# A change to a kernel

A Trainium2 kernel in Tile. Each change is traced through the code before it is run; then its result is given, and at the end why.

## The inputs

From the reference program:

~~~python
D_MODEL = 1024
BATCH = 1
SEQ = 256
DEPTH = 2
N_META = 16
BLOCK = 128
MLA_HEADS = 4
Q_LORA = 256
KV_LORA = 256
QK_NOPE = 128
QK_ROPE = 64
QK_HEAD = QK_NOPE + QK_ROPE
V_HEAD = 128
MLA_WIDTH = MLA_HEADS * V_HEAD
RET_HEADS = 4
RET_HEAD = 128
RET_WIDTH = RET_HEADS * RET_HEAD
MIX_WIDTH = MLA_WIDTH + RET_WIDTH
IN_SIZES = (Q_LORA, KV_LORA, QK_ROPE, RET_WIDTH, RET_WIDTH, RET_WIDTH, RET_WIDTH)
N_IN = sum(IN_SIZES)
D_FF = -(-(8 * D_MODEL) // (3 * 256)) * 256
ROPE_BASE = 10000.0
EPS = 1e-6
NEG_INF = -1e30
GRID_W = 64
CTX_LEN = 256
N_MIXERS = 3
N_POOL_LAYERS = len(range(0, DEPTH, N_MIXERS))
N_DIFF_LAYERS = len(range(1, DEPTH, N_MIXERS))
N_NAT_LAYERS = len(range(2, DEPTH, N_MIXERS))
D_FF_2 = ((8 * D_MODEL // 3 + 255) // 256) * 256
N_MOD = 9
POOL_WINDOWS = (2, 4, 8, 16)
POOL_GROUPS = len(POOL_WINDOWS)
POOL_GW = D_MODEL // POOL_GROUPS
DIFF_HEADS = 8
DIFF_HD = D_MODEL // DIFF_HEADS // 2
NAT_HEADS = 16
NAT_HD = D_MODEL // NAT_HEADS
def setup_inputs(seed=0):
    out = dict(first_inputs(seed))
    for name, value in second_inputs(seed + 1).items():
        if name != "x":
            out[name + "_2"] = value
    return out
def setup_inputs(seed=0):
    import zlib
    import numpy as np
    out = dict(_drawn_inputs(seed))
    spreads = {}
    factors = {'q_a_norm_g': 4.433,
     'q_norm_g': 4.878,
     'k_norm_g': 4.316,
     'mla_out_norm_g': 3.22,
     'ret_norm_g': 5.916,
     'ret_norm_b': 5.604,
     'ffn_norm_g': 3.307,
     'ada_b_2': 6.915,
     'pool_scale_2': 23.113,
     'diff_lam_2': 6.103,
     'diff_subln_g_2': 200.0,
     'ctx_2': 3.047,
     'norm_g_2': 4.728,
     'ffn_w_in_2': 2.729,
     'ffn_w_out_2': 2.731}
    for name, (base, spread) in spreads.items():
        noise = np.random.default_rng([zlib.crc32(name.encode()), seed]).standard_normal(out[name].shape)
        drawn = base * np.exp(spread * noise) if base else spread * noise
        out[name] = __import__('jax').numpy.asarray(drawn.astype(out[name].dtype))
    for name, factor in factors.items():
        out[name] = (out[name] * factor).astype(out[name].dtype)
    return out
~~~

## The kernel

This version passes the check below. Parts that the changes do not touch are left out, as marked.

~~~python
import math
import numpy as np
import concourse.bass as bass
import concourse.bacc as bacc
import concourse.tile as tile
from concourse import mybir
from concourse.bass_utils import run_bass_kernel_spmd
F32 = mybir.dt.float32
F32R = mybir.dt.float32r
AF = mybir.ActivationFunctionType
ALU = mybir.AluOpType
AX = mybir.AxisListType.X
PSUM = bass.MemoryType.PSUM
P = 128
D = 1024
KT = D // P
META = 16
SEQ = 256
L1 = META + SEQ
NTOK = META + SEQ + 256
FF = 2816
FT = FF // P
THIRDS = ((0, 8), (8, 16), (16, 22))
EPS = 1e-6
NEG = -1e30
LAM_INIT = 0.8 - 0.6 * math.exp(-0.3 * 1)
ZT = dict(ckv=0, cq=2, kpe=4, rk=5, rq=9, rv=13, rg=17)
NZ = 21
GAINS = [
# ... lines 30 to 32 left out
GOFF = {}
# ... lines 34 to 37 left out
NG = _o
def build(tc, nc, a):
    with (
        tc.tile_pool(name="const", bufs=1) as cp,
        tc.tile_pool(name="wraw", bufs=4) as wraw,
        tc.tile_pool(name="whi", bufs=4) as whi,
        tc.tile_pool(name="wlo", bufs=4) as wlo,
        tc.tile_pool(name="adaw", bufs=3) as adaw,
        tc.tile_pool(name="small", bufs=2) as small,
        tc.tile_pool(name="pd", bufs=3, space=PSUM) as pd,
        tc.tile_pool(name="pa", bufs=3, space=PSUM) as pa,
        tc.tile_pool(name="pst", bufs=1, space=PSUM) as pstat,
        tc.tile_pool(name="pada", bufs=1, space=PSUM) as pada,
    ):
        def const(name, shape):
            t = cp.tile(list(shape), F32, name=name)
            nc.scalar.dma_start(t, a[name])
            return t
        R = cp.tile([P, KT, NTOK], F32, name="R")
        for k in range(KT):
            nc.sync.dma_start(R[:, k, 0:L1], a["tok"][:, k, 0:L1])
        G = const("gains", [P, NG])
        ones = cp.tile([P, P], F32, name="ones")
        nc.vector.memset(ones, 1.0)
        eps = cp.tile([P, 1], F32, name="eps")
        nc.vector.memset(eps, EPS)
        sel = cp.tile([P, 4, P], F32, name="sel")
# ... lines 65 to 67 left out
        half = cp.tile([P, 32], F32, name="half")
        nc.gpsimd.memset(half, 0.0)
        nc.gpsimd.memset(half[0:64, :], 1.0)
        ident = cp.tile([P, P], F32, name="ident")
        cmat = cp.tile([P, P], F32, name="cmat")
        csil = cp.tile([P, KT, 32], F32, name="cpad")
        lamt = cp.tile([P, 4, 64], F32, name="lam")
        eps192 = cp.tile([P, 1], F32, name="eps192")
        nc.vector.memset(eps192, 192.0 * EPS)
        warm = cp.tile([P, 1], F32, name="warm")
        def sqrt_table(src):
            nc.scalar.activation(warm, src, AF.Sqrt, scale=0.0, bias=eps)
        sqrt_table(eps)
        mod = [cp.tile([P, 72, 2], F32, name=f"mod{i}") for i in range(2)]
        def g(name, i, rows=slice(0, P)):
            c = GOFF[name] + i
            return G[rows, c:c + 1]
        def psd():
            return pd.tile([P, 512], F32, name="psd")
        def psa():
            return pa.tile([P, 512], F32, name="psa")
        def wload(src, cols=1024, eng=None):
            r = wraw.tile([P, 1024], F32, name="wr")
            nc.sync.dma_start(r[:, :cols], src)
            h = whi.tile([P, 1024], F32R, name="wh")
            lo = wlo.tile([P, 1024], F32R, name="wl")
            split(r[:, :cols], h[:, :cols], lo[:, :cols], eng)
            return h, lo
        def wtile(w, i):
            return w[0][:, i * P:(i + 1) * P], w[1][:, i * P:(i + 1) * P]
        def mm3(ps, terms):
            n = len(terms)
            for i, ((ah, al), (bh, bl)) in enumerate(terms):
                nc.tensor.matmul(ps, ah, bh, start=(i == 0), stop=False)
                nc.tensor.matmul(ps, ah, bl, start=False, stop=False)
                nc.tensor.matmul(ps, al, bh, start=False, stop=(i == n - 1))
        def split(src, h, lo, eng=None):
            nc.scalar.copy(h, src)
            (eng or nc.vector).tensor_tensor(out=lo, in0=src, in1=h, op=ALU.subtract)
        def stt(out, in0, scalar, in1, op0, op1):
            nc.vector.scalar_tensor_tensor(out=out, in0=in0, scalar=scalar, in1=in1, op0=op0, op1=op1)
        def tt(out, in0, in1, op):
            nc.vector.tensor_tensor(out=out, in0=in0, in1=in1, op=op)
        def act(out, in_, func, **kw):
            nc.scalar.activation(out, in_, func, **kw)
        def rstd_of(pool, src, n, scale, bias=None):
            sd = pool.tile([P, L1], F32, name="sd")
            act(sd[:, :n], src, AF.Sqrt, scale=scale, bias=eps if bias is None else bias)
            rs = pool.tile([P, L1], F32, name="rs")
            nc.vector.reciprocal(rs[:, :n], sd[:, :n])
            return rs
        def norm_rstd(pool, c0, c1, eng=None):
            eng = eng or nc.gpsimd
            n = c1 - c0
            w = n // 4
            acc = pool.tile([P, L1], F32, name="acc")
            terms = [acc]
            for k in range(KT):
                sq = acc if k == 0 else pool.tile([P, L1], F32, name="sq")
                act(sq[:, :n], R[:, k, c0:c1], AF.Square)
                if k == KT - 1:
                    terms.append(sq)
                elif k > 0:
                    eng.tensor_tensor(out=acc[:, :n], in0=acc[:, :n], in1=sq[:, :n], op=ALU.add)
            ps = psa()
            for i, t in enumerate(terms):
                for q in range(4):
                    nc.tensor.matmul(ps[32 * q:32 * q + 32, :w], ones[:, :32], t[:, q * w:(q + 1) * w],
                                     start=(i == 0), stop=(i == 1))
            rs = rstd_of(pool, ps[:, :w], w, 1.0 / D)
            ps = psa()
            for q in range(4):
                nc.tensor.matmul(ps[:, q * w:(q + 1) * w], sel[:, q, :], rs[:, :w], start=True, stop=True)
            return ps
        def adab(i):
            return G[:, GOFF["adab"] + i * 72:GOFF["adab"] + (i + 1) * 72]
        def ada_units():
            for s in range(6):
                ps = pada.tile([P, 512], F32, name="psada")
                for k in range(KT):
                    for qh in range(2):
                        w = adaw.tile([P, 2, 384], F32, name="aw")
                        nc.sync.dma_start(w, a["ada_w0"][s, k, qh])
                        for qi in range(2):
                            q = qh * 2 + qi
                            nc.tensor.matmul(ps[32 * q:32 * q + 32, :384], csil[:, k, :], w[:, qi, :],
                                             start=(k == 0), stop=(k == KT - 1))
                    if k < KT - 1:
                        yield
                ev = small.tile([P, 512], F32, name="aev")
                nc.scalar.copy(ev[:, :384], ps[:, :384])
                pt = pada.tile([P, 512], F32, name="psada")
                for t in range(3):
                    nc.tensor.transpose(pt[:, t * P:(t + 1) * P], ev[:, t * P:(t + 1) * P], ident)
                for t in range(3):
                    j = s * 3 + t
                    bias = adab(0).rearrange("p (q j) -> p q j", q=4)[:, :, j:j + 1]
                    tt(mod[0].rearrange("p (q j) v -> p q j v", q=4)[:, :, j, :],
                       pt[:, t * P:(t + 1) * P].rearrange("p (q r) -> p q r", q=4)[:, :, 0:2],
                       bias.to_broadcast([P, 4, 2]), ALU.add)
                yield
        def ada_units_v(pool):
            for s in range(9):
                acc = pool.tile([P, 2, 1024], F32, name="vacc")
                for k in range(KT):
                    w = pool.tile([P, 1024], F32, name="vw", bufs=2)
                    nc.sync.dma_start(w, a["ada_w1"][s, k])
                    for v in range(2):
                        c = csil[:, k, v:v + 1]
                        if k == 0:
                            nc.vector.tensor_scalar(out=acc[:, v, :], in0=w, scalar1=c, scalar2=None, op0=ALU.mult)
                        else:
                            stt(acc[:, v, :], w, c, acc[:, v, :], ALU.mult, ALU.add)
                    if k < KT - 1:
                        yield
                ps = pada.tile([P, 512], F32, name="psada")
                for q in range(4):
                    nc.tensor.matmul(ps[32 * q:32 * q + 32, :], ones[:, :32],
                                     acc[:, q // 2, q % 2 * 512:q % 2 * 512 + 512], start=True, stop=True)
                ev = small.tile([P, 512], F32, name="aev")
                nc.scalar.copy(ev, ps)
                pt = pada.tile([P, 512], F32, name="psada")
                for t in range(4):
                    nc.tensor.transpose(pt[:, t * P:(t + 1) * P], ev[:, t * P:(t + 1) * P], ident)
                pv = pt.rearrange("p (t v h r) -> p t v h r", t=4, v=2, h=2)
                for v in range(2):
                    for h in range(2):
                        j = s * 8 + h * 4
                        tt(mod[1][:, j:j + 4, v], pv[:, :, v, h, 0], adab(1)[:, j:j + 4], ALU.add)
                yield
        units = {}
        left = [48, 72]
        def ada(i, n):
            n = min(n, left[i])
            if n > 0:
                with tc.high_priority(offset=0 if i else -200):
                    for _ in range(n):
                        next(units[i])
                left[i] -= n
        units[0] = ada_units()
        def rope_half(out, ps, cos, sin, c0, c1, pool):
            t1 = pool.tile([P, L1], F32, name="rt1")
            t2 = pool.tile([P, L1], F32, name="rt2")
            s = slice(c0, c1)
            n = c1 - c0
            tt(t1[:, s], ps[:, :n], cos[:, s], ALU.mult)
            tt(t2[0:64, s], ps[64:128, :n], sin[64:128, s], ALU.mult)
            tt(t2[64:128, s], ps[0:64, :n], sin[0:64, s], ALU.mult)
            nc.gpsimd.tensor_tensor(out=out, in0=t1[:, s], in1=t2[:, s], op=ALU.add)
        def head_stat(ps, h, n, terms):
            for i, (lhs, sq) in enumerate(terms):
                nc.tensor.matmul(ps[32 * h:32 * h + 32, :n], lhs, sq, start=(i == 0), stop=(i == len(terms) - 1))
        def bcast(rs, h, n):
            ps = psa()
            nc.tensor.matmul(ps[:, :n], sel[:, h, :], rs[:, :n], start=True, stop=True)
            return ps
        def block1_mix(l, tab, H, tables):
# ... lines 225 to 227 left out
            with (
                tc.tile_pool(name=f"mix{l}", bufs=1) as mp,
                tc.tile_pool(name=f"mt{l}", bufs=2) as mt,
            ):
                rs = norm_rstd(small, 0, L1, nc.vector if l == 0 else None)
                for k in range(KT):
                    t = mt.tile([P, L1], F32, name="ht")
                    stt(t, R[:, k, 0:L1], g("attn", l * 8 + k), rs[:, :L1], ALU.mult, ALU.mult)
                    split(t, Hh[:, k, :], Hl[:, k, :])
                def z(t, c0, c1):
                    w = wload(a["w_in"][l, t])
                    ps = psd()
                    mm3(ps[:, :c1 - c0], [(wtile(w, k), (Hh[:, k, c0:c1], Hl[:, k, c0:c1])) for k in range(KT)])
                    return ps
                def lora(t0, c0, gname):
                    n = L1 - c0
                    raw = mp.tile([P, 2, L1], F32, name="raw")
                    hi = mp.tile([P, 2, L1], F32R, name=f"hi_{gname}")
                    lo = mp.tile([P, 2, L1], F32R, name=f"lo_{gname}")
                    pst = pstat.tile([P, 512], F32, name="psst")
                    for i in range(2):
                        ps = z(t0 + i, c0, L1)
                        sq = mt.tile([P, L1], F32, name="ht")
# ... lines 251 to 254 left out
                    for i in range(2):
                        t = mt.tile([P, L1], F32, name="ht")
# ... lines 257 to 264 left out
                sqkp = mp.tile([P, L1], F32, name="sqkp")
                act(sqkp, ps[:, :L1], AF.Square)
                kr = mp.tile([64, L1], F32, name="kr")
                t1 = mt.tile([P, L1], F32, name="rt1")
                t2 = mt.tile([P, L1], F32, name="rt2")
# ... lines 270 to 273 left out
                gqk = mp.tile([P, 1], F32, name="gqk")
                tt(gqk, g("qn", l), g("kn", l), ALU.mult)
                wk = wload(a["w_kv_b"][l, 0])
                kn = [mp.tile([P, L1], F32, name=f"kn{h}") for h in range(4)]
                kp = [mp.tile([P, L1], F32, name=f"kp{h}") for h in range(2)]
                qn = [mp.tile([P, L1], F32, name=f"qn{h}") for h in range(4)]
                qp = [mp.tile([P, L1], F32, name=f"qp{h}") for h in range(4)]
                for h in range(4):
                    nc.gpsimd.memset(qp[h][hi_ if h % 2 == 0 else lo_, :], 0.0)
                pst = pstat.tile([P, 512], F32, name="psst")
                for h in range(4):
                    ps = psd()
                    mm3(ps[:, :L1], [(wtile(wk, h * 2 + k), (ckv[0][:, k, :], ckv[1][:, k, :])) for k in range(2)])
                    sq = mt.tile([P, L1], F32, name="sqh")
# ... lines 288 to 296 left out
                pst = pstat.tile([P, 512], F32, name="psst")
                for h in range(4):
# ... lines 299 to 304 left out
                    sq = mt.tile([P, L1], F32, name="sqh")
# ... lines 306 to 309 left out
                    sq2 = mt.tile([P, L1], F32, name="sqp")
                    act(sq2[:, :nq], ps[:, :nq], AF.Square)
                    t1 = mt.tile([P, L1], F32, name="rt1")
                    t2 = mt.tile([P, L1], F32, name="rt2")
# ... lines 314 to 318 left out
                sd = small.tile([P, L1], F32, name="sd")
# ... lines 320 to 323 left out
                rqt = mp.tile([P, 2, 4], F32, name="rqt")
                if l == 0:
                    nc.tensor.transpose(ps[0:META, 256:384], sd[:, 0:META], ident)
                    rqm = mp.tile([META, 4, 1], F32, name="rqm")
# ... lines 328 to 331 left out
                V = mp.tile([P, 3, 512], F32, name="V")
# ... lines 333 to 342 left out
                Yh = mp.tile([P, 4, L1], F32R, name="Yh")
                Yl = mp.tile([P, 4, L1], F32R, name="Yl")
                Y = ((Yh, Yl), (Hh, Hl))
                PT0 = [mp.tile([P, L1], F32, name=f"pt0_{h}") for h in range(4)]
                for h in range(4):
                    nc.gpsimd.memset(PT0[h], 0.0)
                if l == 0:
# ... lines 350 to 355 left out
                    sm = mp.tile(sh, F32, name="sm_m")
                    mx = mp.tile([META, 4, 1], F32, name="mx_m")
                    sl = mp.tile([META, 4, 1], F32, name="sl_m")
# ... lines 359 to 372 left out
                def out_t(pst, h, v0, v1, v2, p0, p12):
                    ps = psa()
                    nc.tensor.matmul(ps[:, 0:nq], v0, p0, start=True, stop=False)
                    nc.tensor.matmul(ps[:, META - c0:nq], v1, p12[:, 0:256], start=False, stop=False)
                    nc.tensor.matmul(ps[:, 144 - c0:nq], v2, p12[:, 256:384], start=False, stop=True)
                    o = mp.tile([P, L1], F32, name=f"oh{h}")
                    sq = mt.tile([P, L1], F32, name="sqh")
                    act(sq[:, :nq], ps[:, :nq], AF.Square)
                    nc.scalar.copy(o[:, :nq], ps[:, :nq])
                    head_stat(pst, h, nq, [(ones[:, :32], sq[:, :nq])])
                    return o
                os = []
                pst = pstat.tile([P, 512], F32, name="psst")
                for h in range(4):
# ... lines 387 to 390 left out
                    sm = mt.tile([P, 416], F32, name="sm")
                    nm = mt.tile([P, 2], F32, name="nm")
                    sl = mt.tile([P, 2], F32, name="sl")
# ... lines 394 to 398 left out
                    rl = mt.tile([P, 2], F32, name="rl")
# ... lines 400 to 410 left out
                    pt = mt.tile([P, 384], F32, name="pt")
# ... lines 412 to 416 left out
                for h in range(4):
                    ps = bcast(rs, h, nq)
                    t = mt.tile([P, L1], F32, name="ht")
                    stt(t[:, :nq], os[h][:, :nq], g("mlao", l * 4 + h), ps[:, :nq], ALU.mult, ALU.mult)
                    split(t[:, :nq], Yh[:, h, c0:], Yl[:, h, c0:])
                rkt = [mp.tile([P, L1], F32, name=f"rk{h}") for h in range(4)]
                rqq = [mp.tile([P, L1], F32, name=f"rq{h}") for h in range(4)]
                rgs = mp.tile([P, 4, L1], F32, name="rgs")
                Vr = [mp.tile([P, 384], F32, name=f"vr{h}") for h in range(4)]
                for hh in range(4):
                    for t in (5 + hh, 9 + hh, 13 + hh, 17 + hh):
# ... lines 428 to 435 left out
                        elif kind == 2:
                            ps = z(t, 0, L1)
                            f = mt.tile([P, L1], F32, name="ht")
                            nc.scalar.copy(f, ps[:, :L1])
                            pv = psa()
                            nc.tensor.matmul(pv[:, 0:128], f[:, 16:144], cmat, start=True, stop=True)
                            nc.tensor.matmul(pv[:, 128:256], f[:, 144:272], cmat, start=True, stop=True)
                            nc.tensor.matmul(pv[0:META, 256:384], f[:, 0:META], cmat, start=True, stop=True)
                            nc.gpsimd.memset(Vr[h][:, 256:384], 0.0)
                            nc.scalar.copy(Vr[h][:, 0:256], pv[:, 0:256])
                            nc.vector.tensor_copy(Vr[h][0:META, 256:384], pv[0:META, 256:384])
                        else:
                            ps = z(t, c0, L1)
                            act(rgs[:, h, c0:], ps[:, :nq], AF.Silu)
                if l == 0:
                    act(csil, csil, AF.Silu)
                ada(0, 4)
                def wout(half_):
                    yh, yl = Y[half_]
                    for mg in range(4):
                        w = wload(a["w_out"][l, half_, mg])
                        for mi in range(2):
                            m = mg * 2 + mi
                            ps = psd()
                            mm3(ps[:, :nq], [(wtile(w, mi * 4 + k), (yh[:, k, c0:], yl[:, k, c0:]))
                                             for k in range(4)])
                            tt(R[:, m, c0:L1], ps[:, :nq], R[:, m, c0:L1], ALU.add)
                        ada(0, 1)
                os = []
                pst = pstat.tile([P, 512], F32, name="psst")
                for h in range(4):
# ... lines 467 to 471 left out
                    st = mt.tile([P, 384], F32, name="pt")
                    tt(st[:, 0:256], ps[:, 0:256], dec[:, h, 0:256], ALU.mult)
                    tt(st[:, 256:384], ps[:, 256:384], dec[:, h, 0:128], ALU.mult)
                    tt(PT0[h][0:META, c0:], ps0[0:META, c0:L1], dec[0:META, h, c0:], ALU.mult)
                    os.append(out_t(pst, h, Vr[h][:, 256:384], Vr[h][:, 0:128], Vr[h][:, 128:256], PT0[h][:, c0:], st))
                rs = rstd_of(small, pst[:, :nq], nq, 1.0 / 128)
                for h in range(4):
                    ps = bcast(rs, h, nq)
                    t = mt.tile([P, L1], F32, name="ht")
                    stt(t[:, :nq], os[h][:, :nq], g("retg", l * 4 + h), ps[:, :nq], ALU.mult, ALU.mult)
                    t2 = mt.tile([P, L1], F32, name="rt2")
# ... lines 483 to 486 left out
        def gate_up(ws, hs, H, ht, c0, c1):
            n = c1 - c0
            pg, pu = psd(), psd()
            for ps, w in ((pg, ws[0]), (pu, ws[1])):
                mm3(ps[:, :n], [(wtile(w, k), (H[0][:, k, c0:c1], H[1][:, k, c0:c1])) for k in range(KT)])
            sg = ht.tile([P, 512], F32, name="sg")
            act(sg[:, :n], pg[:, :n], AF.Silu)
            hf = ht.tile([P, 512], F32, name="hf")
            tt(hf[:, :n], sg[:, :n], pu[:, :n], ALU.mult)
            split(hf[:, :n], hs[0][:, c0:c1], hs[1][:, c0:c1])
            return sg
        def block1_ffn(l, H):
            c0 = 0 if l == 0 else META
            with (
                tc.tile_pool(name=f"hid{l}", bufs=1) as hp,
                tc.tile_pool(name=f"ht{l}", bufs=2) as ht,
            ):
                rs = norm_rstd(small, c0, L1)
                n = L1 - c0
                for k in range(KT):
                    t = ht.tile([P, L1], F32, name="hn")
                    stt(t[:, c0:], R[:, k, c0:L1], g("ffn", l * 8 + k), rs[:, :n], ALU.mult, ALU.mult)
                    split(t[:, c0:], H[0][:, k, c0:], H[1][:, k, c0:])
                for j0, j1 in THIRDS:
                    hs = []
                    for j in range(j0, j1):
                        w = [wload(a["w_gate_up"][l, j, i]) for i in range(2)]
                        hs.append((hp.tile([P, L1], F32R, name=f"hh{j - j0}"), hp.tile([P, L1], F32R, name=f"hl{j - j0}")))
# ... lines 515 to 517 left out
                        if j % 3 != 2:
                            ada(0, 1)
                    for m in range(KT):
                        w = wload(a["w_down"][l, m, :, j0 * P:j1 * P], (j1 - j0) * P)
                        ps = psd()
                        mm3(ps[:, :n], [(wtile(w, jj), (hs[jj][0][:, c0:], hs[jj][1][:, c0:])) for jj in range(j1 - j0)])
                        tt(R[:, m, c0:L1], ps[:, :n], R[:, m, c0:L1], ALU.add)
        with tc.tile_pool(name="b1", bufs=1) as bp:
            tab = []
            for nm, sh in (("ropem", [P, L1]), ("cosr", [P, L1]), ("sinr", [P, L1]), ("dec", [P, 4, L1]),
                           ("mask", [P, L1])):
                tab.append(bp.tile(sh, F32, name=nm))
            def tables():
                for t, nm in zip(tab[:1] + [ident] + tab[1:] + [cmat, csil, lamt],
                                 ("ropem", "ident", "cosr", "sinr", "dec", "mask", "cmat", "cpad", "lam")):
                    nc.sync.dma_start(t, a[nm])
            H = (bp.tile([P, KT, L1], F32R, name="Hh"), bp.tile([P, KT, L1], F32R, name="Hl"))
            for l in range(2):
                block1_mix(l, tab, H, tables)
                if l == 0:
                    for k in range(KT):
                        nc.sync.dma_start(R[:, k, L1:], a["tok"][:, k, L1:])
                block1_ffn(l, H)
        off = (META, L1)
        def sect(i, s):
            return mod[i][:, s * 8:(s + 1) * 8, :]
        def block2(bp):
            ada(0, 48)
            Hh = bp.tile([P, KT, 512], F32R, name="H2h")
            Hl = bp.tile([P, KT, 512], F32R, name="H2l")
            H = (Hh, Hl)
            As = {}
            def scales(i, n):
                s = n * 3
                A = bp.tile([P, KT, 2], F32, name=f"A{i}{s}")
                gn = G[:, GOFF["n2"] + (i * 3 + n) * 8:GOFF["n2"] + (i * 3 + n + 1) * 8]
                for v in range(2):
                    stt(A[:, :, v], sect(i, s + 1)[:, :, v], 1.0, gn, ALU.add, ALU.mult)
                As[i, n] = A
            def norm2(i, n, v):
                s = n * 3
                A = As[i, n]
                o = off[v]
                rs = norm_rstd(small, o, o + 256)
                for k in range(KT):
                    t = nt_pool.tile([P, 256], F32, name="nt")
                    sh = mod[i][:, s * 8 + k, v:v + 1]
                    c = slice(v * 256, (v + 1) * 256)
                    stt(t, R[:, k, o:o + 256], A[:, k, v:v + 1], rs[:, :256], ALU.mult, ALU.mult)
                    if k % 2:
                        t2 = nt_pool.tile([P, 256], F32, name="nt2", bufs=2)
                        act(t2, t, AF.Identity, bias=sh)
                        split(t2, Hh[:, k, c], Hl[:, k, c], nc.gpsimd)
                    else:
                        act(Hh[:, k, c], t, AF.Identity, bias=sh)
                        stt(Hl[:, k, c], t, sh, Hh[:, k, c].bitcast(F32), ALU.add, ALU.subtract)
            def ffn(i, f, streams, nxt):
                n = f * 2
                hg = bp.tile([P, KT, 2], F32, name=f"hg{i}{f}")
                nc.vector.tensor_scalar(out=hg, in0=sect(i, n * 3 + 2), scalar1=0.5, scalar2=None, op0=ALU.mult)
                with (
                    tc.tile_pool(name=f"hid2{i}{f}", bufs=1) as hp,
                    tc.tile_pool(name=f"ht2{i}{f}", bufs=2) as ht,
                ):
                    nt = 256 * len(streams)
                    both = len(streams) == 2
                    for j0, j1 in THIRDS:
                        hs = []
                        def down(w, m, vs):
                            c0, c1 = vs[0] * 256, vs[-1] * 256 + 256
                            ps = psd()
                            mm3(ps[:, :c1 - c0], [(wtile(w, jj), (hs[jj][0][:, c0:c1], hs[jj][1][:, c0:c1]))
                                                  for jj in range(j1 - j0)])
                            for v in vs:
                                o = v * 256 - c0
                                r = R[:, m, off[v]:off[v] + 256]
                                stt(r, ps[:, o:o + 256], hg[:, m, v:v + 1], r, ALU.mult, ALU.add)
                        for j in range(j0, j1):
                            w = [wload(a["ffn_w_in"][i, f, j, q]) for q in range(2)]
                            hs.append((hp.tile([P, 512], F32R, name=f"hh{j - j0}"),
                                       hp.tile([P, 512], F32R, name=f"hl{j - j0}")))
                            if j == 0:
                                w0 = w
                            if j < 2 and both:
                                if j == 1:
                                    for v in range(2):
                                        for q, wq in enumerate((w0, w)):
                                            gate_up(wq, hs[q], H, ht, v * 256, v * 256 + 256)
                            else:
                                sg = gate_up(w, hs[-1], H, ht, 0, nt)
                                if j == FT - 1:
                                    sqrt_table(sg[:, 0:1])
                                if i == 0 and j < 16:
                                    ada(1, 3)
                        if i == 0 and f == 1 and j1 == FT:
                            ada(1, 72)
                            for q in range(3):
                                scales(1, q)
                        ws = []
                        for m in range(KT):
                            w = wload(a["ffn_w_out"][i, f, m, :, j0 * P:j1 * P], (j1 - j0) * P)
                            if j1 == FT and m >= 5 and both:
                                ws.append(w)
                                if m == KT - 1:
                                    for v in range(2):
                                        for q in range(3):
                                            down(ws[q], 5 + q, (v,))
                                        nxt(v)
                            else:
                                down(w, m, streams)
                    if not both:
                        nxt(0)
            def pool_mix(pp, nxt):
                pg = pp.tile([P, KT, 2], F32, name="pg")
# ... lines 632 to 634 left out
                def project(v):
                    if not w:
                        w.extend(wload(a["pool_w"][q]) for q in range(2))
                    for b in range(2):
                        uh = pp.tile([P, 1024], F32R, name=f"uh{b}")
                        ul = pp.tile([P, 1024], F32R, name=f"ul{b}")
                        for gp in range(2):
                            ps = psd()
                            for gi in range(2):
                                q = gp * 2 + gi
                                ts_ = slice(v * 256 + b * P, v * 256 + b * P + P)
                                mm3(ps[:, gi * 256:(gi + 1) * 256],
                                    [((Hh[:, q * 2 + k, ts_], Hl[:, q * 2 + k, ts_]),
                                      (w[gp][0][:, (gi * 2 + k) * 256:(gi * 2 + k + 1) * 256],
                                       w[gp][1][:, (gi * 2 + k) * 256:(gi * 2 + k + 1) * 256])) for k in range(2)])
                            c = slice(gp * 512, gp * 512 + 512)
                            split(ps, uh[:, c], ul[:, c])
                        U[v, b] = (uh, ul)
                def mix(v):
                    if not mw:
                        mw.extend(wload(a["pool_m"][q], 1024, nc.gpsimd) for q in range(2))
                    for m in range(KT):
                        q = m // 2
                        ps = psd()
                        c = slice(m * P, (m + 1) * P)
                        mm3(ps[:, :256], [((U[v, b][0][:, c], U[v, b][1][:, c]),
                                           (mw[q // 2][0][:, (q % 2 * 2 + b) * 256:(q % 2 * 2 + b + 1) * 256],
                                            mw[q // 2][1][:, (q % 2 * 2 + b) * 256:(q % 2 * 2 + b + 1) * 256]))
                                          for b in range(2)])
                        r = R[:, m, off[v]:off[v] + 256]
                        stt(r, ps[:, :256], pg[:, m, v:v + 1], r, ALU.mult, ALU.add)
                    nxt(v)
                return project, mix
            def diff_mix(nxt):
                with (
                    tc.tile_pool(name="dm", bufs=1) as dp,
                    tc.tile_pool(name="dt", bufs=2) as dt,
                ):
                    cos2 = dp.tile([P, SEQ], F32, name="cos2")
                    nc.scalar.dma_start(cos2, a["cos2"])
                    sin2 = dp.tile([P, SEQ], F32, name="sin2")
                    nc.scalar.dma_start(sin2, a["sin2"])
                    jm = dp.tile([P, 2], F32, name="jm")
                    nc.scalar.dma_start(jm, a["jm"])
                    pr = dp.tile([P, 2, 64], F32, name="lpr")
                    lv = lamt.rearrange("p (i j) d -> p i j d", j=2)
                    tt(pr, lv[:, :, 0, :], lv[:, :, 1, :], ALU.mult)
                    le = dp.tile([P, 2], F32, name="le")
                    nc.vector.tensor_reduce(out=le, in_=pr, axis=AX, op=ALU.add)
                    act(le, le, AF.Exp)
                    nlam = dp.tile([P, 1], F32, name="nlam")
                    stt(nlam, le[:, 1:2], -LAM_INIT, le[:, 0:1], ALU.add, ALU.subtract)
                    gsub = dp.tile([P, 1], F32, name="gsub")
                    nc.vector.tensor_scalar(out=gsub, in0=g("sub", 0), scalar1=1.0 - LAM_INIT, scalar2=None, op0=ALU.mult)
                    V = dp.tile([P, 4, 512], F32, name="Vd")
                    Yh = dp.tile([P, KT, SEQ], F32R, name="Ydh")
                    Yl = dp.tile([P, KT, SEQ], F32R, name="Ydl")
                    def rope2(out, ps):
                        t1 = dt.tile([P, SEQ], F32, name="dt1")
                        t2 = dt.tile([P, SEQ], F32, name="dt2")
                        tt(t1, ps[:, :SEQ], cos2, ALU.mult)
                        tt(t2[0:64], ps[64:128, :SEQ], sin2[64:128], ALU.mult)
                        tt(t2[64:128], ps[0:64, :SEQ], sin2[0:64], ALU.mult)
                        nc.gpsimd.tensor_tensor(out=out, in0=t1, in1=t2, op=ALU.add)
                    def vproj(half_):
                        ws = [wload(a["diff_v"][half_, c]) for c in range(4)]
                        for b in range(4):
                            ps = psd()
                            ts_ = slice(b * P, (b + 1) * P)
                            mm3(ps, [((Hh[:, k, ts_], Hl[:, k, ts_]),
                                      (ws[k // 2][0][:, k % 2 * 512:k % 2 * 512 + 512],
                                       ws[k // 2][1][:, k % 2 * 512:k % 2 * 512 + 512])) for k in range(KT)])
                            nc.scalar.copy(V[:, b, :], ps)
                    def wo(half_):
                        for mg in range(4):
                            w = wload(a["diff_o"][half_, mg])
                            for mi in range(2):
                                m = mg * 2 + mi
                                ps = psd()
                                mm3(ps[:, :SEQ], [(wtile(w, mi * 4 + k), (Yh[:, half_ * 4 + k, :], Yl[:, half_ * 4 + k, :]))
                                                  for k in range(4)])
                                r = R[:, m, off[0]:off[0] + 256]
                                stt(r, ps[:, :SEQ], mod[1][:, 5 * 8 + m, 0:1], r, ALU.mult, ALU.add)
                    hq, hp, os = {}, {}, {}
                    def qproj(h):
                        w = wload(a["diff_qk"][h, 0])
                        qj = dt.tile([P, 2, SEQ], F32, name="qj", bufs=4)
                        ps = psd()
                        mm3(ps[:, :SEQ], [(wtile(w, k), (Hh[:, k, 0:SEQ], Hl[:, k, 0:SEQ])) for k in range(KT)])
                        q = dt.tile([P, SEQ], F32, name="dq")
                        rope2(q, ps)
                        for j in range(2):
                            nc.scalar.activation(qj[:, j, :], q, AF.Copy, scale=jm[:, j:j + 1])
                        hq[h] = qj
                    def kproj(h):
                        qj = hq[h]
                        w = wload(a["diff_qk"][h, 1])
                        kt = dt.tile([P, 512], F32, name="kt", bufs=3)
                        ps = psd()
                        mm3(ps, [(wtile(w, k), (Hh[:, k, :], Hl[:, k, :])) for k in range(KT)])
                        rope2(kt[:, 0:SEQ], ps)
                        nc.scalar.copy(kt[:, SEQ:512], ps[:, SEQ:512])
                        hq[h] = (kt, qj)
                    def scores(h):
                        kt, qj = hq[h]
                        PT = dt.tile([P, 4, SEQ], F32, name="PT", bufs=3)
                        for b in range(2):
                            ex = []
                            sl = dt.tile([P, 2], F32, name="dsl")
                            nm = dt.tile([P, 2], F32, name="dnm")
                            for j in range(2):
# ... lines 746 to 748 left out
                                e = dt.tile([P, 512], F32, name=f"de{j}")
                                act(e, ps, AF.Exp, bias=nm[:, j:j + 1], accum_out=sl[:, j:j + 1])
                                ex.append(e)
                            rl = dt.tile([P, 2], F32, name="drl")
# ... lines 753 to 756 left out
                            ps = pada.tile([P, 512], F32, name="psada")
# ... lines 758 to 761 left out
                    def values(h):
                        ps = pstat.tile([P, 512], F32, name="psst")
                        for kb in range(4):
                            nc.tensor.matmul(ps[:, :SEQ], V[:, kb, h % 4 * P:(h % 4 + 1) * P], hp[h][:, kb, :],
                                             start=(kb == 0), stop=(kb == 3))
                        o = dt.tile([P, SEQ], F32, name=f"do{h % 4}", bufs=1)
                        sq = dt.tile([P, SEQ], F32, name=f"ds{h % 4}", bufs=1)
                        act(sq, ps[:, :SEQ], AF.Square)
                        nc.scalar.copy(o, ps[:, :SEQ])
                        os[h] = (o, sq)
                    def subln(half_):
                        pst = pstat.tile([P, 512], F32, name="psst")
                        for hh in range(4):
                            head_stat(pst, hh, SEQ, [(ones[:, :32], os[half_ * 4 + hh][1])])
                        rs = rstd_of(small, pst[:, :SEQ], SEQ, 1.0 / 128)
                        for hh in range(4):
                            h = half_ * 4 + hh
                            ps = bcast(rs, hh, SEQ)
                            t = dt.tile([P, SEQ], F32, name="dt1")
                            stt(t, os[h][0], gsub, ps[:, :SEQ], ALU.mult, ALU.mult)
                            split(t, Yh[:, h, :], Yl[:, h, :])
# ... lines 783 to 811 left out
            def final(_):
                ps = norm_rstd(small, META, L1)
                with tc.tile_pool(name="fin", bufs=1) as fp:
                    for k in range(KT):
                        t = fp.tile([P, SEQ], F32, name=f"ot{k}")
                        stt(t, R[:, k, META:L1], g("fin", k), ps[:, :SEQ], ALU.mult, ALU.mult)
                        (nc.sync if k % 2 else nc.scalar).dma_start(a["out"][:, k], t)
            def nxt(i, n):
                return lambda v: norm2(i, n, v)
            with tc.tile_pool(name="nt", bufs=3) as nt_pool:
                for n in range(3):
                    scales(0, n)
                with tc.tile_pool(name="adav", bufs=1) as av:
                    units[1] = ada_units_v(av)
                    for v in range(2):
                        norm2(0, 0, v)
                    with tc.tile_pool(name="pm", bufs=1) as pp:
                        project, mix = pool_mix(pp, nxt(0, 2))
                        def enter(v):
                            if v == 1:
                                project(0)
                            norm2(0, 1, v)
                        ffn(0, 0, (0, 1), enter)
# ... lines 835 to 837 left out
                    ffn(0, 1, (0, 1), nxt(1, 0))
                ffn(1, 0, (0, 1), nxt(1, 1))
                diff_mix(nxt(1, 2))
                ffn(1, 1, (0,), final)
        with tc.tile_pool(name="b2", bufs=1) as bp:
            block2(bp)
def _cols(v):
    v = np.asarray(v)
    return v.reshape(-1, P).T
def _tiles(w):
    k, m = w.shape
    return w.reshape(k // P, P, m // P, P).transpose(2, 1, 0, 3).reshape(m // P, P, k)
def _layout(i):
# ... lines 851 to 873 left out
    def proj(w):
        return w.reshape(2, 4, P, 4, 2, P).transpose(0, 3, 2, 4, 1, 5).reshape(2, 4, P, 1024)
    o["w_out"] = np.stack([proj(f["w_out"][l]) for l in range(2)])
    def gu(w):
        return w.reshape(KT, P, 2, FT, P).transpose(3, 2, 1, 0, 4).reshape(FT, 2, P, 1024)
    def dn(w):
        return w.reshape(FT, P, KT, P).transpose(2, 1, 0, 3).reshape(KT, P, FF)
    o["w_gate_up"] = np.stack([gu(f["w_gate_up"][l]) for l in range(2)])
    o["w_down"] = np.stack([dn(f["w_down"][l]) for l in range(2)])
    o["ffn_w_in"] = np.stack([np.stack([gu(f["ffn_w_in_2"][l, s]) for s in range(2)]) for l in range(2)])
    o["ffn_w_out"] = np.stack([np.stack([dn(f["ffn_w_out_2"][l, s]) for s in range(2)]) for l in range(2)])
    o["ada_w0"] = f["ada_w_2"][0].reshape(KT, P, 2, 2, 6, 384).transpose(4, 0, 2, 1, 3, 5)
    o["ada_w1"] = f["ada_w_2"][1].reshape(KT, P, 9, 1024).transpose(2, 0, 1, 3)
    o["pool_w"] = (f["pool_w_2"][0].reshape(2, 2, 2, P, 256).transpose(0, 3, 1, 2, 4).reshape(2, P, 1024))
    wqkv = f["diff_w_qkv_2"][0]
    dims = []
# ... lines 890 to 924 left out
    def angles(n, dim, base):
        inv = (f32(base) ** (-np.arange(0, dim, 2, dtype=f32) / f32(dim))).astype(f32)
        return (np.arange(n, dtype=f32)[:, None] * inv[None, :]).astype(f32).astype(np.float64)
# ... lines 928 to 959 left out
def kernel(**inputs):
    data = _layout(inputs)
# ... lines 962 to 964 left out
    for name, v in data.items():
        v = np.ascontiguousarray(v)
        arrays[f"in_{name}_dram"] = v
        args[name] = nc.dram_tensor(f"in_{name}_dram", v.shape, mybir.dt.from_np(v.dtype), kind="ExternalInput").ap()
    args["out"] = nc.dram_tensor("out_0_dram", (P, KT, SEQ), F32, kind="ExternalOutput").ap()
# ... lines 970 to 975 left out
~~~

## The check

Each version is built for the chip and then run in the instruction-level simulator with its race detector on. The run must end, and the outputs must be finite and agree with the reference within bounds. A version can fail by a data race, a semaphore race, a deadlock, NaN or inf, wrong values, a read of memory that it has not written, or a refusal by the build. The simulator fills memory that was never written with NaN and refuses most reads of bytes that still belong to an earlier tile. Tile gives a tile its slot at its first write; tiles of one tag take their slots in the order in which the code first writes them, while other ready work may be reordered; a deadlock over slots is found when the kernel is built.

## Change 1, to the kernel above

~~~diff
--- before.py
+++ after.py
@@ -42,7 +42,6 @@
         tc.tile_pool(name="wraw", bufs=4) as wraw,
         tc.tile_pool(name="whi", bufs=4) as whi,
         tc.tile_pool(name="wlo", bufs=4) as wlo,
-        tc.tile_pool(name="adaw", bufs=3) as adaw,
         tc.tile_pool(name="small", bufs=2) as small,
         tc.tile_pool(name="pd", bufs=3, space=PSUM) as pd,
         tc.tile_pool(name="pa", bufs=3, space=PSUM) as pa,
@@ -141,40 +140,22 @@
             return ps
         def adab(i):
             return G[:, GOFF["adab"] + i * 72:GOFF["adab"] + (i + 1) * 72]
-        def ada_units():
-            for s in range(6):
-                ps = pada.tile([P, 512], F32, name="psada")
-                for k in range(KT):
-                    for qh in range(2):
-                        w = adaw.tile([P, 2, 384], F32, name="aw")
-                        nc.sync.dma_start(w, a["ada_w0"][s, k, qh])
-                        for qi in range(2):
-                            q = qh * 2 + qi
-                            nc.tensor.matmul(ps[32 * q:32 * q + 32, :384], csil[:, k, :], w[:, qi, :],
-                                             start=(k == 0), stop=(k == KT - 1))
-                    if k < KT - 1:
-                        yield
-                ev = small.tile([P, 512], F32, name="aev")
-                nc.scalar.copy(ev[:, :384], ps[:, :384])
-                pt = pada.tile([P, 512], F32, name="psada")
-                for t in range(3):
-                    nc.tensor.transpose(pt[:, t * P:(t + 1) * P], ev[:, t * P:(t + 1) * P], ident)
-                for t in range(3):
-                    j = s * 3 + t
-                    bias = adab(0).rearrange("p (q j) -> p q j", q=4)[:, :, j:j + 1]
-                    tt(mod[0].rearrange("p (q j) v -> p q j v", q=4)[:, :, j, :],
-                       pt[:, t * P:(t + 1) * P].rearrange("p (q r) -> p q r", q=4)[:, :, 0:2],
-                       bias.to_broadcast([P, 4, 2]), ALU.add)
-                yield
-        def ada_units_v(pool):
-            for s in range(9):
+        def ada_units(i, pool, groups):
+            for s in groups:
                 acc = pool.tile([P, 2, 1024], F32, name="vacc")
                 for k in range(KT):
                     w = pool.tile([P, 1024], F32, name="vw", bufs=2)
-                    nc.sync.dma_start(w, a["ada_w1"][s, k])
+                    nc.sync.dma_start(w, a["ada_w"][i, s, k])
                     for v in range(2):
                         c = csil[:, k, v:v + 1]
-                        if k == 0:
+                        if v == 1 and i == 0:
+                            if k == 0:
+                                act(acc[:, v, :], w, AF.Copy, scale=c)
+                            else:
+                                p = pool.tile([P, 1024], F32, name="vp", bufs=2)
+                                act(p, w, AF.Copy, scale=c)
+                                nc.gpsimd.tensor_tensor(out=acc[:, v, :], in0=acc[:, v, :], in1=p, op=ALU.add)
+                        elif k == 0:
                             nc.vector.tensor_scalar(out=acc[:, v, :], in0=w, scalar1=c, scalar2=None, op0=ALU.mult)
                         else:
                             stt(acc[:, v, :], w, c, acc[:, v, :], ALU.mult, ALU.add)
@@ -193,18 +174,8 @@
                 for v in range(2):
                     for h in range(2):
                         j = s * 8 + h * 4
-                        tt(mod[1][:, j:j + 4, v], pv[:, :, v, h, 0], adab(1)[:, j:j + 4], ALU.add)
+                        tt(mod[i][:, j:j + 4, v], pv[:, :, v, h, 0], adab(i)[:, j:j + 4], ALU.add)
                 yield
-        units = {}
-        left = [48, 72]
-        def ada(i, n):
-            n = min(n, left[i])
-            if n > 0:
-                with tc.high_priority(offset=0 if i else -200):
-                    for _ in range(n):
-                        next(units[i])
-                left[i] -= n
-        units[0] = ada_units()
         def rope_half(out, ps, cos, sin, c0, c1, pool):
             t1 = pool.tile([P, L1], F32, name="rt1")
             t2 = pool.tile([P, L1], F32, name="rt2")
@@ -449,7 +420,6 @@
                             act(rgs[:, h, c0:], ps[:, :nq], AF.Silu)
                 if l == 0:
                     act(csil, csil, AF.Silu)
-                ada(0, 4)
                 def wout(half_):
                     yh, yl = Y[half_]
                     for mg in range(4):
@@ -460,7 +430,6 @@
                             mm3(ps[:, :nq], [(wtile(w, mi * 4 + k), (yh[:, k, c0:], yl[:, k, c0:]))
                                              for k in range(4)])
                             tt(R[:, m, c0:L1], ps[:, :nq], R[:, m, c0:L1], ALU.add)
-                        ada(0, 1)
                 os = []
                 pst = pstat.tile([P, 512], F32, name="psst")
                 for h in range(4):
@@ -500,7 +469,9 @@
             with (
                 tc.tile_pool(name=f"hid{l}", bufs=1) as hp,
                 tc.tile_pool(name=f"ht{l}", bufs=2) as ht,
+                tc.tile_pool(name=f"ada{l}", bufs=1) as av,
             ):
+                units = ada_units(0, av, range(0, 4) if l == 0 else range(4, 9))
                 rs = norm_rstd(small, c0, L1)
                 n = L1 - c0
                 for k in range(KT):
@@ -515,8 +486,10 @@
                         sg = gate_up(w, hs[-1], H, ht, c0, L1)
                         if j == FT - 1:
                             sqrt_table(sg[:, 0:1])
-                        if j % 3 != 2:
-                            ada(0, 1)
+                        if j >= 2:
+                            next(units, None)
+                            if l or j % 4 < 3:
+                                next(units, None)
                     for m in range(KT):
                         w = wload(a["w_down"][l, m, :, j0 * P:j1 * P], (j1 - j0) * P)
                         ps = psd()
@@ -542,7 +515,6 @@
         def sect(i, s):
             return mod[i][:, s * 8:(s + 1) * 8, :]
         def block2(bp):
-            ada(0, 48)
             Hh = bp.tile([P, KT, 512], F32R, name="H2h")
             Hl = bp.tile([P, KT, 512], F32R, name="H2l")
             H = (Hh, Hl)
@@ -571,7 +543,7 @@
                     else:
                         act(Hh[:, k, c], t, AF.Identity, bias=sh)
                         stt(Hl[:, k, c], t, sh, Hh[:, k, c].bitcast(F32), ALU.add, ALU.subtract)
-            def ffn(i, f, streams, nxt):
+            def ffn(i, f, streams, nxt, units=None):
                 n = f * 2
                 hg = bp.tile([P, KT, 2], F32, name=f"hg{i}{f}")
                 nc.vector.tensor_scalar(out=hg, in0=sect(i, n * 3 + 2), scalar1=0.5, scalar2=None, op0=ALU.mult)
@@ -608,9 +580,9 @@
                                 if j == FT - 1:
                                     sqrt_table(sg[:, 0:1])
                                 if i == 0 and j < 16:
-                                    ada(1, 3)
+                                    for _ in range(3):
+                                        next(units, None)
                         if i == 0 and f == 1 and j1 == FT:
-                            ada(1, 72)
                             for q in range(3):
                                 scales(1, q)
                         ws = []
@@ -822,7 +794,7 @@
                 for n in range(3):
                     scales(0, n)
                 with tc.tile_pool(name="adav", bufs=1) as av:
-                    units[1] = ada_units_v(av)
+                    units = ada_units(1, av, range(9))
                     for v in range(2):
                         norm2(0, 0, v)
                     with tc.tile_pool(name="pm", bufs=1) as pp:
@@ -831,11 +803,11 @@
                             if v == 1:
                                 project(0)
                             norm2(0, 1, v)
-                        ffn(0, 0, (0, 1), enter)
+                        ffn(0, 0, (0, 1), enter, units)
                         mix(0)
                         project(1)
                         mix(1)
-                    ffn(0, 1, (0, 1), nxt(1, 0))
+                    ffn(0, 1, (0, 1), nxt(1, 0), units)
                 ffn(1, 0, (0, 1), nxt(1, 1))
                 diff_mix(nxt(1, 2))
                 ffn(1, 1, (0,), final)
@@ -882,8 +854,7 @@
     o["w_down"] = np.stack([dn(f["w_down"][l]) for l in range(2)])
     o["ffn_w_in"] = np.stack([np.stack([gu(f["ffn_w_in_2"][l, s]) for s in range(2)]) for l in range(2)])
     o["ffn_w_out"] = np.stack([np.stack([dn(f["ffn_w_out_2"][l, s]) for s in range(2)]) for l in range(2)])
-    o["ada_w0"] = f["ada_w_2"][0].reshape(KT, P, 2, 2, 6, 384).transpose(4, 0, 2, 1, 3, 5)
-    o["ada_w1"] = f["ada_w_2"][1].reshape(KT, P, 9, 1024).transpose(2, 0, 1, 3)
+    o["ada_w"] = f["ada_w_2"].reshape(2, KT, P, 9, 1024).transpose(0, 3, 1, 2, 4)
     o["pool_w"] = (f["pool_w_2"][0].reshape(2, 2, 2, P, 256).transpose(0, 3, 1, 2, 4).reshape(2, P, 1024))
     wqkv = f["diff_w_qkv_2"][0]
     dims = []
~~~

### Trace

1. The hunks in order.
   - Pools: `adaw` (3 slots of 3072 bytes) is gone.
   - `ada_units`: the old matmul generator for layer 0 is gone. The vector generator becomes `ada_units(i, pool, groups)`, with tags `vacc`, `vw` and a new `vp`, and reads `a["ada_w"][i, s, k]`. For `i == 0` its v=1 half runs on ScalarE and GpSimd.
   - The final add writes `mod[i]` with `adab(i)`. `units`, `left` and `ada` are deleted.
   - `block1_mix`: `ada(0, 4)` and `ada(0, 1)` are removed.
   - `block1_ffn`: a pool `ada{l}`, a generator over groups 0..3 or 4..8, and `next` calls at `j >= 2`.
   - `block2`: `ada(0, 48)` is removed. `ffn` gains `units=None` and uses three `next(units, None)`. `ada(1, 72)` is removed. `units = ada_units(1, av, range(9))` is passed to the two `ffn(0, ...)` calls.
   - `_layout`: `ada_w0` and `ada_w1` become `ada_w`.

2. Does the host layout agree with the reader? Before, `ada_w_2[0]` was reshaped as (8,128,2,2,6,384), so one layer is 1024 by 9216, and `ada_w_2[1]` as (8,128,9,1024), the same size. With DEPTH 2 the whole is (2,8,128,9,1024). `transpose(0, 3, 1, 2, 4)` gives (2,9,8,128,1024). `a["ada_w"][i, s, k]` is then [128,1024], the shape of `vw`. For i=1 it is exactly the old `a["ada_w1"][s, k]`. The loop over `data.items()` in `kernel` makes the tensor under its new name, so no consumer of an old name survives in the printed code.

3. Does `mod[0]` keep its column meaning? The old code put column q*2304 + s*384 + t*128 of the weight at index q*18 + s*3 + t, which is the column divided by 128. The new code: matmul q writes partitions 32q..32q+31 from `acc[:, q // 2, q % 2 * 512:...]`, so v = q//2 and h = q%2. The transpose of `ev` block t puts row 32q+r at `pt[:, t*128 + 32q + r]`, and `"p (t v h r) -> p t v h r"` reads r=0. The destination is `j = s * 8 + h * 4` plus t, that is (s*1024 + h*512 + t*128)/128: the same natural order. `adab(0)[:, j:j + 4]` is natural too, since the old view split the same 72 columns as q*18 + j. For s=8, h=1 the last index is 64+4+3 = 71. In bounds.

4. Is every unit of layer 0 drawn? One group yields 7 times for k=0..6 and once after the adds, 8 in all. l=0: 4 groups, 32 units. The calls come at j=2..21, 20 of them, plus one where `j % 4 < 3`; the excluded j are 3, 7, 11, 15, 19, so 15 more: 35. First trips: j=2 draws 2, j=3 draws 1 (3 total), j=4 draws 2 (5), j=7 brings the total to 10. After j=20 it is 33, and unit 32 ends at the yield behind the s=3 adds. The surplus gets the default `None`.
   l=1: 5 groups, 40 units; `if l or ...` is always true, so 20 × 2 = 40. The 40th `next` runs the s=8 adds and stops at the last `yield`, behind which no instruction remains. All 72 columns are traced before `block2` runs `scales(0, n)`.

5. Is layer 1 complete before `scales(1, q)`, now that the flush `ada(1, 72)` is gone? There are 9 × 8 = 72 units. The calls sit in the `else` of `if j < 2 and both`, so j=2..15, 14 × 3 = 42 in `ffn(0, 0)`. `ffn(0, 1)` gets the same generator through `units` and has another 42, of which 30 suffice, done at j=11. The scales come after j=21 (`j1 == FT`). In `ffn(1, ...)` `units` is None, but `if i == 0 and j < 16` keeps `next` from being called on it. The count holds.

6. Is `csil` ready and are its columns right? `tables()` loads it, `act(csil, csil, AF.Silu)` in the l=0 mix precedes `block1_ffn(0, H)`, and the first `next` is at j=2. Columns 0 and 1 are the two v in the old i=1 code as well, and the old `ada_w0` path kept rows r=0..1 for v. `ident` is loaded by the same `tables()`.

7. The new engine path. k=0, v=0: VectorE writes `acc[:, 0, :]`; v=1: `act(acc[:, v, :], w, AF.Copy, scale=c)` writes the other half in full. k=1..7: `act(p, w, AF.Copy, scale=c)` writes all 1024 columns of `vp`, and GpSimd adds it to `acc[:, 1, :]`. Nothing is read before it is written: both halves are set at k=0. Are the operands legal? `c` is [128,1], and the Trainium skill states that ScalarE's scale may be a per-partition pointer; `qproj` uses the same form with `jm`. `acc` and `p` are in SBUF, so GpSimd touches no PSUM. All are float32 starting at partition 0.

8. Orders across engines. GpSimd at k needs ScalarE's `p` and the acc from k=0 (ScalarE) or its own earlier add. These are tile accesses, so waits are generated. The same-engine add on `acc` reads the partitions that each core itself wrote. The ones-matmuls read both halves of `acc`, hence wait for VectorE and GpSimd. VectorE and GpSimd may block one another on their shared port, which costs time only.

9. Slots: `vacc` has one. Group s+1's k=0 writes wait for the four matmuls of group s. Those need only acc, and the `psada` slot. `psada` has one slot: `ps` is freed by the ScalarE copy to `ev`; `pt` then takes it and is freed by the adds. `aev` has two slots. `vw` with two is freed by VectorE and ScalarE; `vp` with two by GpSimd. Does any of these wait on a later tile of its own tag? Group s never needs anything of group s+1, so no cycle appears. The `next` calls stand between whole FFN steps; `wr`, `wh`, `wl` and `psd` tiles are not held by a unit.

10. PSUM use: four matmuls with `start=True, stop=True` into quadrants q=0..3 of one bank, 512 columns each. Zero regions are per bank and quadrant, and no group stays open over another. The removed layer-0 code held `psada` open over 8 units; nothing needs that now.

11. Space in `block1_ffn`: the new pool has 8192 + 2×4096 + 2×4096 = 24576 bytes, less 9216 from `adaw`. Around it: weights 49152, `small` about 12800, `b1` 26112, `hid` 17408, `ht` 10368, constants near 26000. The sum is about 166 KB, well below 208 KiB. Adav in block 2 has no `vp`, because `i == 0` is false there, so block 2 only shrinks.

12. Could a deleted name still be called? The printed remainder has no `ada(`, `left` or `units[`; lines left out are not judged. Loss of `high_priority` changes scheduling order only. Does ending a generator after its pool closes emit anything? The l=1 generator is suspended at its final `yield`, with no code behind it except loop exit.

13. Forecast: no fault followed. The arithmetic is float32 throughout, with a sum over k on GpSimd instead of PSUM, within rounding of the old one. The riskiest new access is the GpSimd read-modify-write of `acc[:, 1, :]`; it is closed by the k=0 `act(acc[:, v, :], w, AF.Copy, scale=c)` that writes it whole. The tightest count is the 40 units in l=1, met exactly by 20 × 2 calls. A pass is expected.

Verdict before the run: it passes the check (chance of passing: 91 in 100).

### Result

The version passed the check.

## Why change 1 passed

A near version read memory that it had not written, or went out of bounds:

~~~text
RuntimeError: Attempt to read data for sbuf tensor mod0_114 (id: 18) accessed memory that's uninitialized
~~~

From that version to this one:

~~~diff
--- before.py
+++ after.py
@@ -489,5 +489,5 @@
                         if j >= 2:
                             next(units, None)
-                            if j % 4 < (2 if l == 0 else 3):
+                            if l or j % 4 < 3:
                                 next(units, None)
                     for m in range(KT):
~~~

The delicate point is the draw count. Flushes such as `ada(0, 48)` are gone, and `next(units, None)` neither completes a group nor complains when too few calls are made. Each group of `ada_units` takes eight draws, and only the eighth runs the adds into `mod[i]`.

For `l == 0`, four groups need 32 draws. `if j >= 2:` gives 20, and `j % 4 < 3` adds 15, making 35. For `l == 1`, five groups need 40. `if l or j % 4 < 3:` doubles all 20, making exactly 40.

The near version used `j % 4 < (2 if l == 0 else 3)`. That gives 20 + 10 = 30 for `l == 0` and 20 + 15 = 35 for `l == 1`. Groups 3 and 8 therefore never reach their adds, leaving `mod[0]` columns 24 to 31 and 64 to 71 unwritten. `norm2(0, 1, v)` reads the former through `sh`, and `hg` of `ffn(0, 1, ...)` reads the latter through `sect(i, n * 3 + 2)`.

The message names `mod0_114` as uninitialized but not the reading instruction. The rule that decides is the simulator's refusal to read unwritten memory, as the message states; the counts come from the code.

On a chip. No chip run of this version is shown, and a pass in the simulator leaves that open.

The trace in hindsight. The forecast was right. Step 4 decided it: its totals of 35 draws for 32 units and 40 for 40 recount correctly, as do the 42 and 30 of step 5.

Step 13 is false in "with a sum over k on GpSimd instead of PSUM": that holds only for the v=1 half of layer 0, while v=0 accumulates on VectorE through `stt`. It also names the GpSimd add as the riskiest access, though the near run failed on the draw count that it lists second.

The pass settles step 12's reservation about left-out lines: none of them stops the build or the run over a deleted name. It also settles, in the simulator, the layout of steps 2 and 3 and the rounding judged in step 13.

To carry over. When a change removes the flush that drained a work generator and draws it with `next(units, None)`, count the draws on every branch against the units up to the last write, and find who reads the parts that a shortfall leaves unwritten.
